# A change to a kernel

A Trainium2 kernel in raw Bass. Each change is traced through the code before it is run; then its result is given, and at the end why.

## The inputs

From the reference program:

~~~python
D_MODEL = 1024
BATCH = 1
SEQ = 512
DEPTH = 2
HEAD_DIM = 64
N_HEADS = D_MODEL // HEAD_DIM
SB_HEADS = N_HEADS // 2
NSA_HEADS = N_HEADS - SB_HEADS
NSA_KV_GROUPS = 2
FOX_HEADS = N_HEADS
CMP_LEN = 32
CMP_STRIDE = 16
SEL_LEN = 64
SEL_TOP = 16
WINDOW = 512
N_BRANCH = 3
Q_BLOCK = 128
ROPE_THETA = 500000.0
ROT_DIM = HEAD_DIM // 4
D_FF = 256 * ((8 * D_MODEL // 3 + 255) // 256)
CONV_WIDTH = 3
NORM_EPS = 1e-6
N_EVEN = (DEPTH + 1) // 2
N_ODD = DEPTH // 2
SB_W = SB_HEADS * HEAD_DIM
NSA_QW = NSA_HEADS * HEAD_DIM
NSA_KVW = NSA_KV_GROUPS * HEAD_DIM
EVEN_SPLITS = (SB_W, SB_W, SB_W, NSA_QW) + (NSA_KVW,) * 6 + (NSA_HEADS * N_BRANCH,)
EVEN_IN = sum(EVEN_SPLITS)
FOX_W = FOX_HEADS * HEAD_DIM
ODD_SPLITS = (FOX_W, FOX_W, FOX_W, FOX_HEADS)
ODD_IN = sum(ODD_SPLITS)
N_ATT_HEADS = 8
ATT_W = N_ATT_HEADS * HEAD_DIM
N_IDX_HEADS = 4
IDX_DIM = HEAD_DIM
INDEX_TOPK_MAX = 256
D_SSM = D_MODEL
SSM_HEAD_DIM = 64
N_SSM_HEADS = D_SSM // SSM_HEAD_DIM
N_GROUPS = 2
def setup_inputs(seed=0):
    out = dict(first_inputs(seed))
    for name, value in second_inputs(seed + 1).items():
        if name != "x":
            out[name + "_2"] = value
    return out
def setup_inputs(seed=0):
    import zlib
    import numpy as np
    out = dict(_drawn_inputs(seed))
    spreads = {}
    factors = {'attn_norm': 3.016,
     'ev_cmp_pos_k': 8.0,
     'ffn_conv_b': 3.983,
     'final_norm': 2.742,
     'b_ada_2': 2.801,
     'norm_g_2': 3.016,
     'conv_b_2': 8.0,
     'd_skip_2': 3.855,
     'ssm_norm_g_2': 4.88}
    for name, (base, spread) in spreads.items():
        noise = np.random.default_rng([zlib.crc32(name.encode()), seed]).standard_normal(out[name].shape)
        drawn = base * np.exp(spread * noise) if base else spread * noise
        out[name] = jnp.asarray(drawn.astype(out[name].dtype))
    for name, factor in factors.items():
        out[name] = (out[name] * factor).astype(out[name].dtype)
    return out
~~~

## The kernel

This version passes the check below. Parts that the changes do not touch are left out, as marked.

~~~python
# ... lines 1 to 3 stand in the diff
from concourse import mybir
F32 = mybir.dt.float32
F32R = mybir.dt.float32r
BF16 = mybir.dt.bfloat16
ALU = mybir.AluOpType
ACT = mybir.ActivationFunctionType
AX = mybir.AxisListType
P = 128
D = 1024
KD = D // P
SEQ = 512
NT = SEQ // P
DH = 64
# ... lines 17 to 23 left out
NCMP = 31
CMP_LEN = 32
CMP_STRIDE = 16
TOPK = 128
RAW = 5
# ... lines 29 to 34 stand in the diff
    return [(layer, j // KD, j % KD) for j in range(first, first + (2 if n < 2 else 1))]
def stream():
    tiles = []
    def full(name, layer, cols):
        for k in range(KD):
            tiles.append((name, layer, k * P, cols))
    def proj(name, layer, start, width):
        for i in range(0, width, P):
            full(name, layer, list(range(start + i, start + min(i + P, width))))
    def tall(name, layer, kt, first=0):
# ... lines 45 to 56 left out
    sq, sk, sv, nq, kc, vc, ksl, vsl, kwn, vwn, g = 0, 512, 1024, 1536, 2048, 2176, 2304, 2432, 2560, 2688, 2816
# ... lines 58 to 76 left out
        for part in range(3):
# ... lines 78 to 103 left out
def vec_layout():
    at, n = {}, 0
# ... lines 106 to 114 left out
        at[name, layer] = n
# ... lines 116 to 132 left out
def constants():
# ... lines 134 to 147 left out
    def rope(rot, theta, pos):
        half = rot // 2
# ... lines 150 to 185 left out
    put(b, CB, "strictT", np.where(i[:, None] >= i[None, :], NEG, 0.0))
    put(b, CB, "cmp", np.repeat(np.where(seen, 0.0, NEG)[:, :, None, :], 4, axis=2))
    sn = np.zeros((96, 16), np.float32)
    for q in range(3):
# ... lines 190 to 195 stand in the diff
    def __getitem__(self, at):
        p, part, k, f = at
        return self.parts[part][p, k, f]
class Signal:
    def __init__(self, sem, known, final=False):
        self.sem, self.known, self.count, self.at = sem, known or {}, 0, {}
        self.final = final
    def mark(self, key=None, n=1):
        self.count += n
        assert key is None or key not in self.at, key
        self.at[key] = self.count
        return self.sem, n
# ... lines 208 to 227 stand in the diff
def build(nc, ins, out, known=None, final=False):
    stream_of, x_in, vec_in, cf_in, cb_in, rot_in = ins
    tiles = stream()
    kinds = ["PE" if t[0].startswith("ev_cmp") else "DVE" if t[0] == "w_ada_2" else "split" for t in tiles[::KD]]
    place = np.cumsum([k == "split" for k in kinds]) - 1
    splits = [p for p, k in enumerate(kinds) if k == "split"]
    ada_panel = dict(zip([st for l in range(2) for n in range(FC) for st in ada_steps(l, n)],
                         [p for p, k in enumerate(kinds) if k == "DVE"]))
    n_tiles = stream_of.shape[0] * KD
    with ExitStack() as ctx:
        def sb(name, shape, dt=F32):
            return ctx.enter_context(nc.sbuf_tensor(name, shape, dt))
# ... lines 240 to 252 left out
        arena_r = nc.alloc_sbuf_tensor_at("arena_r", [P, ARENA], F32R, offset=arena_at)
        psum = [ctx.enter_context(nc.psum_tensor(f"bank{i}", [P, SEQ], F32)) for i in range(NBANK)]
        mean_bank = ctx.enter_context(nc.psum_tensor("mean_bank", [P, SEQ], F32))
# ... lines 256 to 263 stand in the diff
        const_landed = ctx.enter_context(nc.semaphore("const_landed"))
        out_stored = ctx.enter_context(nc.semaphore("out_stored"))
        def cst(name):
            o, w = CF[name]
            return cf[:, o:o + w]
        def cstb(name):
            o, w = CB[name]
            return cb[:, o:o + w]
# ... lines 272 to 274 left out
        class Area:
            def __init__(self, base=0):
                self.at = base
            def take(self, *shape):
                n = int(np.prod(shape))
                a = arena[:, self.at:min(self.at + n, ARENA)]
                self.at += n
                assert self.at <= ARENA, self.at
                if len(shape) == 2:
                    a = a.rearrange("p (a b) -> p a b", a=shape[0])
                elif len(shape) == 3:
                    a = a.rearrange("p (a b c) -> p a b c", a=shape[0], b=shape[1])
                return a
            def take_r(self, *shape):
                at = self.at
                self.take(int(np.prod(shape)))
                a = arena_r[:, at:self.at]
                if len(shape) == 2:
                    return a.rearrange("p (a b) -> p a b", a=shape[0])
                return a.rearrange("p (a b c) -> p a b c", a=shape[0], b=shape[1])
            def take16(self, n):
                a = arena[:, self.at:self.at + n // 2].bitcast(BF16)
                self.at += n // 2
                return a
        ident = cst("ident")
        identb = cstb("ident")
        tile_no = [0]
        def mm(pe, *args, done=None, ends=None, **kw):
            i = pe.matmul(*args, **kw)
            if done is not None:
                i.then_inc(*filled.mark(done))
                if ends is not None:
                    filled.at["panel", ends] = filled.count
            elif ends is not None:
                i.then_inc(*filled.mark(("panel", ends)))
            return i
        def tp(pe, *args, done=None):
            i = pe.transpose(*args)
            if done is not None:
                i.then_inc(*filled.mark(done))
            return i
        def landed(eng, panel):
            eng.wait_ge(panel_landed[panel % RAW], 16 * (panel // RAW + 1))
# ... lines 318 to 330 left out
        def pe_linear(pe, key, n, rhs, rows, ready):
            bank = banks.take(pe, (key, n))
            for k in range(rows):
# ... lines 334 to 336 left out
                last = k == rows - 1
                mm(pe, bank[:, :], lhsT=hi, rhs=rhs[:, 0, k, :], start=(k == 0), stop=False)
                mm(pe, bank[:, :], lhsT=hi, rhs=rhs[:, 1, k, :], start=False, stop=False)
                mm(pe, bank[:, :], lhsT=lo, rhs=rhs[:, 0, k, :], start=False, stop=last,
                   done=(key, n) if last else None, ends=ends)
            banks.panel_of[key, n] = (tile_no[0] - 1) // KD
        def pe_turn(pe, key, n, src, width=P):
            pe.wait_ge(*act_made[key, "T", n])
            bank = banks.take(pe, (key, "nat", n))
            for t in range(NT):
                tp(pe, bank[:, t * width:(t + 1) * width], src[0:width, t * P:(t + 1) * P], ident[0:width, 0:width],
                   done=(key, "nat", n) if t == NT - 1 else None)
        def turned_bank(key, n, width=P):
# ... lines 350 to 385 left out
        def act_square(act, key, src, k, waits):
# ... lines 387 to 390 left out
            act.activation(hv[:, k % 4, :], src[:, k, :], ACT.Square).then_inc(*act_made.mark((key, "sq", k)))
        def pe_mean(pe, key, k):
            pe.wait_ge(*act_made[key, "sq", k])
            mm(pe, mean_bank[:, :], lhsT=cst("mean_d"), rhs=hv[:, k % 4, :], start=(k == 0), stop=(k == KD - 1),
               done=(key, "m", k))
        def dve_inverse(dve, key, r, bank, last):
            dve.wait_ge(*filled[last])
            dve.tensor_scalar(r, bank, EPS, None, ALU.add).then_inc(*dve_made.mark((key, "eps")))
# ... lines 399 to 403 left out
        def norm(key, gain, free=None, mod=None, to_x=False):
# ... lines 405 to 419 left out
            def dve_part(dve):
# ... lines 421 to 424 left out
                for k in range(KD + 1):
# ... lines 426 to 433 left out
                    if k and not to_x:
# ... lines 435 to 438 left out
                        else:
                            dve.wait_ge(*act_made[(key, j), "hi"])
                            dve.scalar_tensor_tensor(out=lo, in0=hv[:, j % 4, :], scalar=mod[1](j),
                                                     in1=hi.bitcast(F32), op0=ALU.add, op1=ALU.subtract)\
                               .then_inc(*dve_made.mark(((key, j), "lo")))
# ... lines 444 to 450 stand in the diff
                for w in ready:
                    pe.wait_ge(*w)
# ... lines 453 to 459 stand in the diff
                           done=None if extra else (key, "s", i))
                        for j, (a, b, c, w) in enumerate(extra):
                            for wt in w:
                                pe.wait_ge(*wt)
                            mm(pe, bank[:, c:c + b.shape[-1]], lhsT=a, rhs=b, start=False, stop=j == len(extra) - 1,
                               done=(key, "s", i) if j == len(extra) - 1 else None)
                    if 2 <= i < M + 2:
                        j = i - 2
# ... lines 468 to 474 stand in the diff
                    if i >= 3:
                        j = i - 3
# ... lines 477 to 488 stand in the diff
                        if i >= 3:
                            act.wait_ge(*filled[key, "t", i - 3])
# ... lines 491 to 497 stand in the diff
                        if j >= 3:
                            act.wait_ge(*filled[key, "o", j - 3])
# ... lines 500 to 505 stand in the diff
                        W = maps[i]["width"]
                        dve.wait_ge(*filled[key, "s", i])
                        if i >= 3:
                            dve.wait_ge(*act_made[key, "p", i - 3])
                        dve.tensor_reduce(mx(i), banks[key, "s", i][:, 0:W], AX.X, ALU.max, negate=True)\
                           .then_inc(*dve_made.mark((key, "max", i)))
                    if 1 <= i < M + 1:
                        j = i - 1
                        dve.wait_ge(*act_made[key, "p", j])
                        dve.reciprocal(sm(j), sm(j)).then_inc(*dve_made.mark((key, "inv", j)))
# ... lines 516 to 519 left out
                    if 2 <= i < M + 2 and not on_act[i - 2]:
# ... lines 521 to 527 left out
                        banks.drain((key, "t", j), "dve_made")
                    if i >= 3:
# ... lines 530 to 534 left out
                        if m["add"] is not None:
                            dve.wait_ge(*m["add"])
                            dve.scalar_tensor_tensor(out=m["out"], in0=o, scalar=sm(j), in1=m["out"], op0=ALU.mult,
                                                     op1=ALU.add).then_inc(*dve_made.mark((key, "out", j)))
                        else:
# ... lines 540 to 545 stand in the diff
                for w in waits:
                    pe.wait_ge(*w)
                for k in range(n):
                    bank = banks.take(pe, (key, k))
                    for t in range(NT):
                        tp(pe, bank[:, t * P:(t + 1) * P], src[:, t, k * P:(k + 1) * P], ident,
                           done=(key, k) if t == NT - 1 else None)
            def act_part(act):
                for w in free:
                    act.wait_ge(*w)
                for k in range(0, n, 2):
                    act.wait_ge(*filled[key, k])
                    act.activation(dst[:, k, :], banks[key, k][:, :], ACT.Copy).then_inc(*act_made.mark((key, k)))
                    banks.drain((key, k), "act_made")
            def dve_part(dve):
                for w in free:
                    dve.wait_ge(*w)
                for k in range(1, n, 2):
                    dve.wait_ge(*filled[key, k])
                    dve.tensor_copy(dst[:, k, :], banks[key, k][:, :]).then_inc(*dve_made.mark((key, k)))
                    banks.drain((key, k), "dve_made")
# ... lines 567 to 569 left out
        def turned_parts(key, src, dst, waits):
            def pe_part(pe):
                for w in waits:
                    pe.wait_ge(*w)
                for k in range(KD):
                    bank = banks.take(pe, (key, k))
                    for t in range(NT):
                        tp(pe, bank[:, t * P:(t + 1) * P], src[:, t, k * P:(k + 1) * P], ident,
                           done=(key, k) if t == NT - 1 else None)
# ... lines 579 to 582 left out
            def dve_part(dve):
                for k in range(KD):
                    dve_lo(dve, dst[:, 0, k, :], dst[:, 1, k, :], banks[key, k][:, :], (key, k))
                    banks.drain((key, k), "dve_made")
# ... lines 587 to 589 left out
        def project(items, ready, rtmp, vt, table=None):
# ... lines 591 to 613 left out
            def act_part(act):
                for i, it in enumerate(items):
# ... lines 616 to 618 left out
                    else:
# ... lines 620 to 622 left out
                        if kind == "turn":
                            j = turns.index(i)
                            if j >= 2:
                                prev = items[turns[j - 2]]
# ... lines 627 to 654 left out
        def item(key, n, kind, dst=None, **kw):
            return dict(key=key, n=n, kind=kind, dst=dst, **kw)
        def back_to_x(key, src, rows, ready, nxt, gate=None):
# ... lines 658 to 670 left out
        def dve_residual(dve, key, gate=None):
            for n in range(KD):
# ... lines 673 to 680 left out
                banks.drain((key, n), "dve_made")
# ... lines 682 to 689 left out
        def dve_conv_taps(dve, key, n, cv, ws):
# ... lines 691 to 699 left out
            banks.drain((key, n), "dve_made")
        def rope_parts(key, n, dst, table, width=SEQ):
# ... lines 702 to 707 left out
            def dve_part(dve, tmp):
                dve.wait_ge(*filled[key, "rot", n])
                dve.tensor_tensor(tmp, banks[key, "rot", n][:, 0:width], sin, ALU.mult)\
                   .then_inc(*dve_made.mark((key, "sin", n)))
                banks.drain((key, "rot", n), "dve_made")
                dve.tensor_tensor(dst, dst, cos, ALU.mult).then_inc(*dve_made.mark((key, "cos", n)))
                dve.wait_ge(*dve_made[key, "cos", n])
                dve.tensor_tensor(dst, dst, tmp, ALU.add).then_inc(*dve_made.mark((key, "roped", n)))
            return pe_part, dve_part
# ... lines 717 to 725 stand in the diff
        x_nat = A.take(NT, D)
        def pe_start(pe):
            pe.wait_ge(x_landed, 16)
            pe.wait_ge(const_landed, 48)
        def all_consts(eng):
            eng.wait_ge(const_landed, 48)
        then(pe=pe_start, act=all_consts, dve=all_consts, pool=all_consts)
        then(turned("x", x_nat, xT, KD, []))
        prog["pe"].append(lambda pe: [pe_mean(pe, "h0", k) for k in range(KD)])
        prog["act"].append(lambda act: [act_square(act, "h0", xT, k, [turned_at("x")(k)]) for k in range(KD)])
        prog["act"].append(lambda act: keep_up(act, "act", ("kvc", 0)))
        prog["dve"].append(lambda dve: keep_up(dve, "dve", ("kvc", 0)))
        then(norm("h0", ("attn_norm", 0)))
        A = Area()
        sq, sk = A.take(4, SEQ), A.take(4, SEQ)
# ... lines 741 to 758 stand in the diff
        items += [item("nq", n, "rope", nq[:, n, :], scale=SCALE) for n in range(4)]
        items += [item("vsw", n, "turn", vsw[:, n, :, :]) for n in range(2)]
        items += [item("gates", 0, "turn", gates, width=24, func=ACT.Sigmoid)]
        items += [item("sk", n, "copy", sk[:, n, :]) for n in range(4)]
        items += [item("sq", n, "copy", sq[:, n, :], scale=SCALE) for n in range(4)]
        items += [item("sv", n, "turn", sv[:, :, n * P:(n + 1) * P]) for n in range(4)]
        def dve_rot(dve):
            dve.wait_ge(rot_landed, 16)
        then(dve=dve_rot)
        then(project(items, h_at("h0"), rtmp, vt, ROPE8))
        def dve_kin(dve):
            for n, name in enumerate(("pos_k", "pos_v")):
                dve.wait_ge(*act_made["kvc", n])
                o = VEC[name, 0]
                pos = vec[:, o:o + CMP_LEN].rearrange("p (l c) -> p l c", c=1).to_broadcast([P, CMP_LEN, NCMP])
                for half in range(2):
                    ls = slice(half * CMP_STRIDE, (half + 1) * CMP_STRIDE)
                    first = half * CMP_STRIDE
                    src = kvc[:, n, first:first + NCMP * CMP_STRIDE].rearrange("p (c l) -> p l c", l=CMP_STRIDE)
                    dve.tensor_tensor(kin[:, n, ls, :], src, pos[:, ls, :], ALU.add)\
                       .then_inc(*dve_made.mark(("kin", n, half)))
        then(dve=dve_kin)
        rope_c = rope_parts("kcr", 0, kcr[:, 0:NCMP], ("perm8", cst("cosc"), cst("sinc")), NCMP)
        def pe_compress(pe):
            for n in range(2):
                for half in range(2):
                    pe.wait_ge(*dve_made["kin", n, half])
# ... lines 786 to 792 left out
        def act_compress(act):
# ... lines 794 to 796 left out
            banks.drain(("cmp", 0), "act_made")
            act.wait_ge(*filled["cmp", 1])
            act.activation(vcn[0:NCMP, :], banks["cmp", 1][0:NCMP, 0:P], ACT.Copy).then_inc(*act_made.mark("vcn"))
            banks.drain(("cmp", 1), "act_made")
        def dve_compress(dve):
            rope_c[1](dve, rtmp[:, 0, 0:NCMP])
        then(pe=pe_compress, act=act_compress, dve=dve_compress)
# ... lines 804 to 806 left out
        def pe_cmp(pe):
            pe.wait_ge(*dve_made["kcr", "roped", 0])
            pe.wait_ge(*dve_made["nq", "roped", 3])
            pe.wait_ge(*act_made["vcn"])
            for qt in range(NT):
# ... lines 812 to 819 left out
                for half in range(2):
                    bank = banks.take(pe, ("ct", qt, half))
                    for j in range(4):
                        h = 4 * half + j
                        tp(pe, bank[0:32, j * P:(j + 1) * P], cpx[:, 32 * h:32 * h + 32], ident,
                           done=("ct", qt, half) if j == 3 else None)
                bank = banks.take(pe, ("co", qt))
                for h in range(8):
# ... lines 828 to 830 left out
                    mm(pe, bank[:, h * DH:(h + 1) * DH], lhsT=cpt[0:NCMP, h // 4, (h % 4) * P:(h % 4 + 1) * P],
                       rhs=vcn[0:NCMP, g * DH:(g + 1) * DH], start=True, stop=True,
                       done=("co", qt) if h == 7 else None)
        def act_cmp(act):
            for qt in range(NT):
                act.wait_ge(*dve_made["csub", qt, 1])
                act.activation(cpx, cpx, ACT.Exp).then_inc(*act_made.mark(("cexp", qt)))
                for half in range(2):
                    act.wait_ge(*filled["ct", qt, half])
                    if qt:
                        act.wait_ge(*filled["co", qt - 1])
                    act.activation(cpt[0:32, half, :], banks["ct", qt, half][0:32, :], ACT.Copy)\
                       .then_inc(*act_made.mark(("cpt", qt, half)))
                    banks.drain(("ct", qt, half), "act_made")
        def dve_cmp(dve):
            for qt in range(NT):
                if qt:
                    dve.wait_ge(*filled["ct", qt - 1, 1])
                for g in range(2):
# ... lines 850 to 858 left out
                    banks.drain(("cs", qt, g), "dve_made")
# ... lines 860 to 862 left out
                dve.tensor_tensor(by_head(cpx), by_head(cpx), seen, ALU.mult).then_inc(*dve_made.mark(("c01", qt)))
                dve.wait_ge(*dve_made["c01", qt])
                dve.tensor_reduce(den, by_head(cpx), AX.X, ALU.add).then_inc(*dve_made.mark(("cden", qt)))
# ... lines 866 to 868 left out
                dve.tensor_tensor(den, den, dzero, ALU.add).then_inc(*dve_made.mark(("cd1", qt)))
# ... lines 870 to 872 left out
                if qt == 0:
                    dve.wait_ge(*act_made["gates", "turned", 0])
                dve.tensor_tensor(den, den, gates[:, qt, 0:24:3], ALU.mult).then_inc(*dve_made.mark(("cg", qt)))
                dve.wait_ge(*dve_made["cg", qt])
                dve.wait_ge(*filled["co", qt])
                dve.tensor_tensor(onat[:, qt, 512:1024].rearrange("p (h c) -> p h c", h=8),
                                  by_head(banks["co", qt][:, :]),
                                  den.rearrange("p (h c) -> p h c", c=1).to_broadcast([P, 8, DH]), ALU.mult)\
                   .then_inc(*dve_made.mark(("cout", qt)))
                banks.drain(("co", qt), "dve_made")
        then(pe=pe_cmp, act=act_cmp, dve=dve_cmp)
        def small_cols(base, i, n=3):
            return small[:, base + i % n:base + i % n + 1]
        maps = []
        for b in range(2):
            for h in range(8):
                g, c = divmod(h, 4)
                r = slice(DH * g, DH * g + DH)
                for qt in range(NT):
                    W = (qt + 1) * P
                    maps.append(dict(
                        q=nq[r, c, qt * P:W], k=ksw[r, b, 0:W], width=W,
                        masks=[(identb, cstb("causal"), qt * P, ())],
                        v=lambda t, b=b, g=g: vsw[:, b, t, g * DH:(g + 1) * DH],
# ... lines 897 to 986 stand in the diff
        then(back_to_x("mix0", oT, KD, lo_of("ot0"), "f0"))
        csil, mod, gsc = small[:, 64:72], small[:, 80:128], small[:, 128:144]
        prog["act"].insert(1, lambda act: act.activation(csil, vec[:, VEC["c", 0]:VEC["c", 0] + KD], ACT.Silu)
                           .then_inc(*act_made.mark("csil")))
        def ffn(layer, nxt, hfree, arena_free):
            key = f"f{layer}"
            then(norm(key, ("ffn_norm", layer), hfree))
            A = Area()
# ... lines 995 to 1020 left out
            def dve_mod(dve, l, b):
# ... lines 1022 to 1026 left out
                banks.drain(("mod", l, b), "dve_made")
# ... lines 1028 to 1036 left out
            def parts(first):
# ... lines 1038 to 1094 left out
        then(act=act_rot)
        then(norm("h1", ("attn_norm", 1), filled[("f0", "b"), FC - 1]))
        A = Area()
# ... lines 1098 to 1101 left out
        rest, rest2 = PT1[:, 0, :], PT1[:, 1, :]
# ... lines 1103 to 1139 left out
        items = [item("f", 0, "own", do=dve_f)]
# ... lines 1141 to 1143 left out
        then(act=lambda act: act.wait_ge(*filled[("f0", "y"), KD - 1]), dve=lambda dve: dve.wait_ge(*filled[("f0", "y"), KD - 1]))
        then(project(items, h_at("h1"), None, vt1))
        then(act=act_f, dve=dve_cum)
        maps = []
# ... lines 1148 to 1163 left out
        then(act=lambda act: [act_square(act, "L0h", xT, k, [dve_made["xn", "scaled", k]]) for k in range(KD)],
             pe=lambda pe: [pe_mean(pe, "L0h", k) for k in range(KD)])
        ROPE32 = ("perm32", rot[:, 0, :], rot[:, 1, :])
        def block2(l, nxt, hfree, arena_free):
# ... lines 1168 to 1188 left out
            onat = A.take(NT, 512)
            Pb = A.take(3, SEQ)
            rtmp = relu = Area(A.at).take(2, SEQ)
            PT = A.take(3, SEQ)
# ... lines 1193 to 1198 left out
            items = [item(K + "qi", n, "rope", qi[:, n, :]) for n in range(2)]
# ... lines 1200 to 1417 left out
            def dve_ssd(dve):
# ... lines 1419 to 1433 left out
                for g in range(2):
                    dve.wait_ge(*act_made[K + "cb", g])
                    c3 = cbt[:, g, :].rearrange("p (t w) -> p t w", t=NT)
                    tri = cst("causalT").rearrange("p (t w) -> p t w", t=1).to_broadcast([P, NT, P])
# ... lines 1438 to 1445 left out
                for t in range(NT - 1):
# ... lines 1447 to 1453 left out
                    for g in range(2):
# ... lines 1455 to 1459 left out
                        else:
                            dve.wait_ge(*act_made[K + "cd"])
                            dve.wait_ge(*dve_made[K + "st", t - 1, g])
                            prev = st[:, t - 1, g * 512:(g + 1) * 512].rearrange("p (h c) -> p h c", h=8)
# ... lines 1464 to 1507 left out
            at = A.at
# ... lines 1509 to 1559 left out
            def pe_gn(pe):
                for g in range(2):
                    bank = banks.take(pe, (K + "gn", "mean", g))
                    for j in range(4):
                        pe.wait_ge(*act_made[K + "gn", "sq", 4 * g + j])
                        mm(pe, bank[:, :], lhsT=cst("mean_g"), rhs=sq2[:, 4 * g + j, :], start=(j == 0), stop=(j == 3),
                           done=(K + "gn", "mean", g) if j == 3 else None)
# ... lines 1567 to 1607 left out
            def dve_merge(dve):
                for n in range(0, KD, 2):
                    for m in (n, n + 1):
                        keep_up(dve, "dve", (K + "ya", m))
                    for m in (n, n + 1):
                        keep_up(dve, "dve", (K + "gls", m))
                        for j, key in enumerate(("ya", "ys")):
# ... lines 1615 to 1618 left out
                            banks.drain((K + key, m), "dve_made")
                        dve.wait_ge(*pool_made[K + "mg", m])
                        dve_lo(dve, mg[:, 0, m, :], mg[:, 1, m, :], sg[:, m % 2, 0, :], (K + "mg", m))
            def pool_merge(pool):
                for n in range(KD):
                    for j in range(2):
                        pool.wait_ge(*dve_made[K + "tg", n, j])
                    pool.tensor_tensor(sg[:, n % 2, 0, :], sg[:, n % 2, 0, :], sg[:, n % 2, 1, :], ALU.add)\
                        .then_inc(*pool_made.mark((K + "mg", n)))
# ... lines 1628 to 1632 left out
        A = Area()
        y_nat = A.take(NT, D)
        def pe_back(pe):
            for k in range(KD):
                pe.wait_ge(*dve_made["fin", "scaled", k])
            for t in range(NT):
                for half in range(2):
                    bank = banks.take(pe, ("back", t, half))
                    for j in range(4):
                        tp(pe, bank[:, j * P:(j + 1) * P], xT[:, half * 4 + j, t * P:(t + 1) * P], ident,
                           done=("back", t, half) if j == 3 else None)
        def act_back(act):
            act.wait_ge(*filled["L1out", KD - 1])
            for t in range(NT):
# ... lines 1647 to 1649 left out
                banks.drain(("back", t, 0), "act_made")
# ... lines 1651 to 1654 left out
        def dve_back(dve):
            for t in range(NT):
# ... lines 1657 to 1659 left out
                banks.drain(("back", t, 1), "dve_made")
        then(pe=pe_back, act=act_back, dve=dve_back)
# ... lines 1662 to 1664 left out
        def _(sp):
            for i in range(n_panels):
                if i >= RAW:
                    old = i - RAW
                    kind = kinds[old]
                    sp.wait_ge(*(dve_made["w_lo", old] if kind == "split" else filled["panel", old] if kind == "PE"
                                 else dve_made["ada panel", old]))
                sp.dma_start(ring[:, i % RAW, :, :].rearrange("p k w -> p (k w)"), stream_of[i])\
                  .then_inc(panel_landed[i % RAW], 16)
        @block.scalar
        def _(act):
            act.dma_start(x_nat, x_in.rearrange("(t p) d -> p t d", p=P)).then_inc(x_landed, 16)
            act.dma_start(vec[:, :], vec_in).then_inc(const_landed, 16)
            act.dma_start(cf[:, :], cf_in).then_inc(const_landed, 16)
# ... lines 1679 to 1699 stand in the diff
    assert len(tiles) % KD == 0
    a = np.zeros((len(tiles) // KD, P, KD, P), np.float32)
    for t, (name, layer, row, cols) in enumerate(tiles):
        w = inputs[name][layer]
        d = a[t // KD, :, t % KD, :]
        if isinstance(cols, str):
# ... lines 1706 to 1740 left out
def kernel(**inputs):
# ... lines 1742 to 1748 left out
    def program(known, final=False):
        nc = bacc.Bacc("TRN2", target_bir_lowering=False, num_devices=1)
        ins = [nc.dram_tensor(n + "_dram", a.shape, mybir.dt.from_np(a.dtype), kind="ExternalInput").ap()
               for n, a in arrays.items()]
        out = nc.dram_tensor("out_dram", (SEQ, D), F32, kind="ExternalOutput").ap()
        return nc, build(nc, ins, out, known, final)
    _, known = program(None)
    _, known = program(known)
    nc, _ = program(known, final=True)
    r = run(nc, [{n + "_dram": a for n, a in arrays.items()}], core_ids=[0])
    return np.asarray(r.results[0]["out_dram"]).reshape(1, SEQ, D)
~~~

## The check

Each version is built for the chip and then run in the instruction-level simulator with its race detector on. The run must end, and the outputs must be finite and agree with the reference within bounds. A version can fail by a data race, a semaphore race, a deadlock, NaN or inf, wrong values, a read of memory that it has not written, or a refusal by the build. The simulator fills memory that was never written with NaN and refuses most reads of bytes that still belong to an earlier tile.

## Change 1, to the kernel above

~~~diff
--- before.py
+++ after.py
@@ -1,3 +1,4 @@
+from collections.abc import Iterator
 from contextlib import ExitStack
 import numpy as np
 import concourse.bass as bass
@@ -29,6 +30,7 @@
 PARTS = 3
 ARENA = 22850
 NBANK = 7
+ALL_BANKS = tuple(range(NBANK))
 LAYERS = 2
 def ada_steps(layer, n):
     first = 2 * n if n < 2 else n + 2
@@ -190,6 +192,20 @@
         sn[32 * q + np.arange(16), np.arange(16)] = -1.0
     put(b, CB, "selneg", sn)
     return f, b, rot
+def finish(steps):
+    if isinstance(steps, Iterator):
+        for _ in steps:
+            pass
+def alternate(order, *parts):
+    def program(functions):
+        def run(eng):
+            steps = [f(eng) if f else iter(()) for f in functions]
+            for i in order:
+                next(steps[i], None)
+            for rest in steps:
+                finish(rest)
+        return run
+    return [program(functions) for functions in zip(*parts)]
 class Pair:
     def __init__(self, hi, lo):
         self.parts = hi, lo
@@ -208,20 +224,22 @@
     def __getitem__(self, key):
         return self.sem, self.known.get(key, 1) if not self.final else self.known[key]
 class Banks:
-    def __init__(self, aps, signals, order, drained, panel_of):
-        self.aps, self.signals = aps, signals
-        self.number = {key: n for n, key in enumerate(order or [])}
-        self.known, self.order, self.drained = drained, [], {}
-        self.last_panel, self.panel_of = panel_of, {}
-    def take(self, pe, key):
-        n = len(self.order)
-        self.order.append(key)
-        if n >= NBANK:
-            name, count = self.known.get(self.order[n - NBANK]) if self.known else (next(iter(self.signals)), 1)
+    def __init__(self, places, signals, known):
+        self.places, self.signals, self.known = places, signals, known or {}
+        self.at, self.drained, self.last, self.turn, self.panel_of = {}, {}, {}, {}, {}
+        self.last_panel = self.known.get("panel_of")
+    def take(self, pe, key, pool=ALL_BANKS):
+        n = self.turn.get(pool, 0)
+        self.turn[pool] = n + 1
+        place = pool[n % len(pool)]
+        if place in self.last:
+            name, count = self.known["drained"][self.last[place]] if self.known else (next(iter(self.signals)), 1)
             pe.wait_ge(self.signals[name].sem, count)
-        return self.aps[n % NBANK]
+        self.last[place] = key
+        self.at[key] = place
+        return self.places[place]
     def __getitem__(self, key):
-        return self.aps[self.number[key] % NBANK if self.number else 0]
+        return self.places[self.known["at"][key] if self.known else 0]
     def drain(self, key, name):
         self.drained[key] = (name, self.signals[name].count)
 SIGNALS = ["bank_filled", "act_made", "dve_made", "pool_made"]
@@ -256,8 +274,11 @@
         signals = {name: Signal(ctx.enter_context(nc.semaphore(name)), known and known["signals"][name], final)
                    for name in SIGNALS}
         filled, act_made, dve_made, pool_made = (signals[n] for n in SIGNALS)
-        banks = Banks(psum, signals, known and known["order"], known and known["drained"],
-                      known and known["panel_of"])
+        places = dict(enumerate(psum))
+        places["half"] = mean_bank[:, 0:SEQ // 2]
+        for i in range(4):
+            places["eighth", i] = mean_bank[:, SEQ // 2 + i * DH:SEQ // 2 + (i + 1) * DH]
+        banks = Banks(places, signals, known)
         panel_landed = [ctx.enter_context(nc.semaphore(f"panel_landed{i}")) for i in range(RAW)]
         rot_landed = ctx.enter_context(nc.semaphore("rot_landed"))
         x_landed = ctx.enter_context(nc.semaphore("x_landed"))
@@ -444,7 +465,7 @@
             return act_part, pe_part, dve_part
         def h_at(key):
             return lambda k: dve_made[(key, k), "lo"]
-        def softmax_maps(key, maps, Pb, PT, mx, sm, ready, deferred=None):
+        def softmax_maps(key, maps, Pb, PT, mx, sm, ready, two=ALL_BANKS, out=ALL_BANKS):
             M = len(maps)
             on_act = [i % 2 == 0 for i in range(M)]
             def pe_part(pe):
@@ -453,7 +474,7 @@
                 for i in range(M + 3):
                     if i < M:
                         m = maps[i]
-                        bank = banks.take(pe, (key, "s", i))
+                        bank = banks.take(pe, (key, "s", i), two)
                         W = m["width"]
                         extra = m["masks"]
                         mm(pe, bank[:, 0:W], lhsT=m["q"], rhs=m["k"], start=True, stop=not extra,
@@ -468,7 +489,7 @@
                         m = maps[j]
                         n = m["width"] // P
                         pe.wait_ge(*act_made[key, "p", j])
-                        bank = banks.take(pe, (key, "t", j))
+                        bank = banks.take(pe, (key, "t", j), two)
                         for t in range(n):
                             tp(pe, bank[:, t * P:(t + 1) * P], Pb[:, j % 3, t * P:(t + 1) * P], ident,
                                done=(key, "t", j) if t == n - 1 else None)
@@ -477,12 +498,13 @@
                         m = maps[j]
                         n = m["width"] // P
                         pe.wait_ge(*(act_made if on_act[j] else dve_made)[key, "pt", j])
-                        bank = banks.take(pe, (key, "o", j))
+                        bank = banks.take(pe, (key, "o", j), out)
                         for t in range(n):
                             mm(pe, bank[:, 0:DH], lhsT=PT[:, j % 3, t * P:(t + 1) * P], rhs=m["v"](t), start=(t == 0),
                                stop=(t == n - 1), done=(key, "o", j) if t == n - 1 else None)
+                    yield
             def act_part(act):
-                for i in range(M + 2):
+                for i in range(M + 3):
                     if i < M:
                         W = maps[i]["width"]
                         act.wait_ge(*dve_made[key, "max", i])
@@ -491,7 +513,7 @@
                         act.activation(Pb[:, i % 3, 0:W], banks[key, "s", i][:, 0:W], ACT.Exp, bias=mx(i),
                                        accum_out=sm(i)).then_inc(*act_made.mark((key, "p", i)))
                         banks.drain((key, "s", i), "act_made")
-                    if i >= 2 and on_act[i - 2]:
+                    if 2 <= i < M + 2 and on_act[i - 2]:
                         j = i - 2
                         W = maps[j]["width"]
                         act.wait_ge(*filled[key, "t", j])
@@ -500,6 +522,7 @@
                         act.activation(PT[:, j % 3, 0:W], banks[key, "t", j][:, 0:W], ACT.Copy)\
                            .then_inc(*act_made.mark((key, "pt", j)))
                         banks.drain((key, "t", j), "act_made")
+                    yield
             def dve_part(dve):
                 for i in range(M + 3):
                     if i < M:
@@ -540,6 +563,7 @@
                             dve.tensor_scalar(m["out"], o, sm(j), None, ALU.mult)\
                                .then_inc(*dve_made.mark((key, "out", j)))
                         banks.drain((key, "o", j), "dve_made")
+                    yield
             return act_part, pe_part, dve_part
         def turned(key, src, dst, n, waits, free=()):
             def pe_part(pe):
@@ -717,9 +741,8 @@
         prog = {"act": [], "pe": [], "dve": [], "pool": []}
         def then(parts=None, **kw):
             if parts is not None:
-                prog["act"].append(parts[0])
-                prog["pe"].append(parts[1])
-                prog["dve"].append(parts[2])
+                for e, f in zip(("act", "pe", "dve", "pool"), parts):
+                    prog[e].append(f)
             for e, f in kw.items():
                 prog[e].append(f)
         A = Area()
@@ -741,18 +764,21 @@
         sv = A.take(NT, 512)
         nq = A.take(4, SEQ)
         onat = A.take(NT, D)
-        nsa_at = A.at
-        kvc = A.take(2, SEQ)
         ksw = A.take(2, SEQ)
         vsw = A.take(2, NT, P)
         gates = A.take(NT, 24)
         kcr = A.take(32)
         vcn = A.take(P)
-        rtmp = A.take(2, SEQ)
-        cpx, cpt = A.take(256), A.take(2, SEQ)
-        vt = A.take(2, SEQ)
-        kin = Area(A.at).take(2, CMP_LEN, NCMP)
+        B = Area(A.at)
+        kvc = B.take(2, SEQ)
+        kin = B.take(2, CMP_LEN, NCMP)
+        rtmp = B.take(2, SEQ)
+        cpx, cpt = B.take(256), B.take(2, SEQ)
+        vt = B.take(2, SEQ)
         Pb, PT = A.take(3, SEQ), A.take(3, SEQ)
+        def lower(area):
+            return [area.take((NT - kt) * P) for kt in range(NT)]
+        za, sp, aa = lower(A), lower(A), lower(A)
         ROPE8 = ("perm8", rot[:, 0, :], rot[:, 1, :])
         items = [item("kvc", n, "copy", kvc[:, n, :]) for n in range(2)]
         items += [item("ksw", n, "rope", ksw[:, n, :]) for n in range(2)]
@@ -897,90 +923,103 @@
                         out=onat[:, qt, 512 + h * DH:512 + (h + 1) * DH],
                         gate=gates[:, qt, 3 * h + 1 + b:3 * h + 2 + b],
                         add=dve_made["cout", qt] if b == 0 else dve_made["nsa", "out", h * NT + qt]))
-        then(softmax_maps("nsa", maps, Pb, PT, lambda i: small_cols(32, i), lambda i: small_cols(36, i, 6),
-                          [dve_made["vsw", "turned", 1], dve_made["nq", "roped", 3]]))
-        A = Area(nsa_at)
-        za = A.take(2, SEQ)
-        sp = A.take(2, NT, SEQ)
-        aa = A.take(NT, SEQ)
+        nsa = softmax_maps("nsa", maps, Pb, PT, lambda i: small_cols(32, i), lambda i: small_cols(36, i, 6),
+                           [dve_made["vsw", "turned", 1], dve_made["nq", "roped", 3], dve_made["cout", NT - 1]],
+                           (4, 5, 6), tuple(("eighth", i) for i in range(4)))
+        SB, STEPS = 8, 8
+        def from_kt(bank, kt):
+            return bank[:, kt * P:SEQ]
         def pe_sb(pe):
             pe.wait_ge(*dve_made["sv", "turned", 3])
-            def scores(h):
+            def scores(h, kt):
                 r = slice(DH * (h % 2), DH * (h % 2) + DH)
-                for kt in range(NT - 1, -1, -1):
-                    bank = banks.take(pe, ("z", h, kt))
-                    mm(pe, bank[:, kt * P:SEQ], lhsT=sk[r, h // 2, kt * P:(kt + 1) * P], rhs=sq[r, h // 2, kt * P:SEQ],
-                       start=True, stop=True, done=("z", h, kt))
-            def sums(h):
-                for kt in range(NT - 1, -1, -1):
-                    bank = banks["z", h, kt]
-                    pe.wait_ge(*pool_made["sp", h, kt])
-                    mm(pe, bank[:, kt * P:(kt + 1) * P], lhsT=identb, rhs=cstb("strictT"), start=False, stop=False,
-                       skip_group_check=True)
-                    mm(pe, bank[:, kt * P:SEQ], lhsT=cst("tri"), rhs=sp[:, h % 2, kt, kt * P:SEQ], start=False,
-                       stop=(kt == NT - 1), skip_group_check=True, done=("r", h, kt) if kt == NT - 1 else None)
-                    for jt in range(kt + 1, NT):
-                        mm(pe, bank[:, jt * P:SEQ], lhsT=cst("nones"), rhs=sp[:, h % 2, jt, jt * P:SEQ], start=False,
-                           stop=(jt == NT - 1), skip_group_check=True, done=("r", h, kt) if jt == NT - 1 else None)
-            def values(h):
-                for kt in range(NT):
+                bank = banks.take(pe, ("z", h, kt), (kt,))
+                mm(pe, from_kt(bank, kt), lhsT=sk[r, h // 2, kt * P:(kt + 1) * P], rhs=sq[r, h // 2, kt * P:SEQ],
+                   start=True, stop=True, done=("z", h, kt))
+            def sums(h, kt):
+                bank = banks["z", h, kt]
+                pe.wait_ge(*pool_made["sp", h, kt])
+                mm(pe, bank[:, kt * P:(kt + 1) * P], lhsT=identb, rhs=cstb("strictT"), start=False, stop=False,
+                   skip_group_check=True)
+                for jt in range(kt, NT):
+                    mm(pe, from_kt(bank, jt), lhsT=cst("tri" if jt == kt else "nones"), rhs=sp[jt], start=False,
+                       stop=(jt == NT - 1), skip_group_check=True, done=("r", h, kt) if jt == NT - 1 else None)
+            def values(h, first):
+                for kt in range(first + 2):
                     pe.wait_ge(*act_made["a", h, kt])
-                bank = banks.take(pe, ("so", h))
-                for qt in range(NT):
+                bank = banks.take(pe, ("so", h), ("half",)) if first == 0 else banks["so", h]
+                for qt in (first, first + 1):
                     for kt in range(qt + 1):
-                        mm(pe, bank[:, qt * DH:(qt + 1) * DH], lhsT=aa[:, kt, qt * P:(qt + 1) * P],
+                        mm(pe, bank[:, qt * DH:(qt + 1) * DH], lhsT=aa[kt][:, (qt - kt) * P:(qt - kt + 1) * P],
                            rhs=sv[:, kt, h * DH:(h + 1) * DH], start=(kt == 0), stop=(kt == qt),
                            done=("so", h) if (qt, kt) == (NT - 1, NT - 1) else None)
-            scores(0)
-            for h in range(8):
-                sums(h)
-                if h + 1 < 8:
-                    scores(h + 1)
-                values(h)
+            for step in range(SB * STEPS + 4):
+                h, r = divmod(step, STEPS)
+                if h < SB and r < NT:
+                    scores(h, NT - 1 - r)
+                if h < SB and r >= 5:
+                    for kt in ((3, 2), (1,), (0,))[r - 5]:
+                        sums(h, kt)
+                if h and r in (1, 2):
+                    values(h - 1, 2 * (r - 1))
+                yield
         def act_sb(act):
-            act.wait_ge(*filled["nsa", "o", 63])
-            for h in range(8):
-                for kt in range(NT - 1, -1, -1):
-                    b = kt % 2
-                    z = banks["z", h, kt][:, kt * P:SEQ]
-                    t = za[:, b, kt * P:SEQ]
-                    act.wait_ge(*filled["z", h, kt])
-                    if h or kt < NT - 2:
-                        prev = (h, kt + 2) if kt + 2 < NT else (h - 1, kt - 2)
-                        act.wait_ge(*dve_made["sp0", prev[0], prev[1]])
-                    act.activation(t, z, ACT.Abs).then_inc(*act_made.mark(("z1", h, kt)))
-                    act.wait_ge(*act_made["z1", h, kt])
-                    act.activation(t, t, ACT.Exp, scale=-1.0).then_inc(*act_made.mark(("z2", h, kt)))
-                    act.wait_ge(*act_made["z2", h, kt])
-                    act.activation(t, t, ACT.Ln, bias=1.0).then_inc(*act_made.mark(("z3", h, kt)))
-                for kt in range(NT - 1, -1, -1):
-                    act.wait_ge(*filled["r", h, kt])
-                    if h:
-                        act.wait_ge(*filled["so", h - 1])
-                    act.activation(aa[:, kt, kt * P:SEQ], banks["z", h, kt][:, kt * P:SEQ], ACT.Exp)\
-                       .then_inc(*act_made.mark(("a", h, kt)))
-                    banks.drain(("z", h, kt), "act_made")
+            def head(h, kt):
+                act.wait_ge(*filled["z", h, kt])
+                if h:
+                    act.wait_ge(*dve_made["sp0", h - 1, kt])
+                act.activation(za[kt], from_kt(banks["z", h, kt], kt), ACT.Abs).then_inc(*act_made.mark(("z1", h, kt)))
+                act.wait_ge(*act_made["z1", h, kt])
+                act.activation(za[kt], za[kt], ACT.Exp, scale=-1.0).then_inc(*act_made.mark(("z2", h, kt)))
+            def weights(h, kt):
+                act.wait_ge(*filled["r", h, kt])
+                if h:
+                    act.wait_ge(*filled["so", h - 1])
+                act.activation(aa[kt], from_kt(banks["z", h, kt], kt), ACT.Exp).then_inc(*act_made.mark(("a", h, kt)))
+                banks.drain(("z", h, kt), "act_made")
+            for step in range(SB * STEPS + 4):
+                h, r = divmod(step, STEPS)
+                if h and r == 0:
+                    weights(h - 1, 0)
+                if h < SB and r < NT:
+                    head(h, NT - 1 - r)
+                if h < SB and r == 4:
+                    for kt in range(NT - 1, -1, -1):
+                        act.wait_ge(*act_made["z2", h, kt])
+                        act.activation(za[kt], za[kt], ACT.Ln, bias=1.0).then_inc(*act_made.mark(("z3", h, kt)))
+                if h < SB and r >= 6:
+                    for kt in ((3, 2), (1,))[r - 6]:
+                        weights(h, kt)
+                yield
         def dve_sb(dve):
-            for h in range(8):
-                for kt in range(NT - 1, -1, -1):
-                    dve.wait_ge(*act_made["z3", h, kt])
-                    if h >= 2:
-                        dve.wait_ge(*filled["r", h - 2, 0])
-                    dve.scalar_tensor_tensor(out=sp[:, h % 2, kt, kt * P:SEQ], in0=banks["z", h, kt][:, kt * P:SEQ],
-                                             scalar=0.0, in1=za[:, kt % 2, kt * P:SEQ], op0=ALU.max, op1=ALU.add)\
-                       .then_inc(*dve_made.mark(("sp0", h, kt)))
-                dve.wait_ge(*filled["so", h])
-                dve.tensor_copy(onat[:, :, h * DH:(h + 1) * DH],
-                                banks["so", h][:, 0:NT * DH].rearrange("p (t c) -> p t c", t=NT))\
-                   .then_inc(*dve_made.mark(("sbout", h)))
-                banks.drain(("so", h), "dve_made")
+            for step in range(SB * STEPS + 4):
+                h, r = divmod(step, STEPS)
+                if h < SB and r == 4:
+                    for kt in range(NT - 1, -1, -1):
+                        dve.wait_ge(*act_made["z3", h, kt])
+                        if h:
+                            dve.wait_ge(*filled["r", h - 1, 0])
+                        dve.scalar_tensor_tensor(out=sp[kt], in0=from_kt(banks["z", h, kt], kt), scalar=0.0,
+                                                 in1=za[kt], op0=ALU.max, op1=ALU.add)\
+                           .then_inc(*dve_made.mark(("sp0", h, kt)))
+                if h and r == 3:
+                    o = h - 1
+                    dve.wait_ge(*filled["so", o])
+                    dve.tensor_copy(onat[:, :, o * DH:(o + 1) * DH],
+                                    banks["so", o][:, 0:NT * DH].rearrange("p (t c) -> p t c", t=NT))\
+                       .then_inc(*dve_made.mark(("sbout", o)))
+                    banks.drain(("so", o), "dve_made")
+                yield
         def pool_sb(pool):
-            for h in range(8):
-                for kt in range(NT - 1, -1, -1):
-                    pool.wait_ge(*dve_made["sp0", h, kt])
-                    d = sp[:, h % 2, kt, kt * P:(kt + 1) * P]
-                    pool.tensor_tensor(d, d, cst("strict"), ALU.mult).then_inc(*pool_made.mark(("sp", h, kt)))
-        then(pe=pe_sb, act=act_sb, dve=dve_sb, pool=pool_sb)
+            for step in range(SB * STEPS + 4):
+                h, r = divmod(step, STEPS)
+                if h < SB and r == 4:
+                    for kt in range(NT - 1, -1, -1):
+                        pool.wait_ge(*dve_made["sp0", h, kt])
+                        d = sp[kt][:, 0:P]
+                        pool.tensor_tensor(d, d, cst("strict"), ALU.mult).then_inc(*pool_made.mark(("sp", h, kt)))
+                yield
+        then(alternate([0, 1] * (SB * STEPS + 4), (act_sb, pe_sb, dve_sb, pool_sb), (*nsa, None)))
         oT = Area().take_r(2, KD, SEQ)
         then(act=lambda act: keep_up(act, "act", ("mix0", 0)), dve=lambda dve: keep_up(dve, "dve", ("mix0", 0)))
         then(turned_parts("ot0", onat, oT, [dve_made["sbout", 7], dve_made["nsa", "out", 63]]))
@@ -1679,21 +1718,21 @@
             act.dma_start(cb[:, :], cb_in).then_inc(const_landed, 16)
             act.dma_start(rot[:, :, :].rearrange("p a b -> p (a b)"), rot_in[:, 0:2 * SEQ]).then_inc(rot_landed, 16)
             for part in prog["act"]:
-                part(act)
+                finish(part(act))
         @block.tensor
         def _(pe):
             for part in prog["pe"]:
-                part(pe)
+                finish(part(pe))
         @block.vector
         def _(dve):
             for part in prog["dve"]:
-                part(dve)
+                finish(part(dve))
         @block.gpsimd
         def _(pool):
             for part in prog["pool"]:
-                part(pool)
+                finish(part(pool))
     assert tile_no[0] == n_tiles, (tile_no[0], n_tiles)
-    return {"signals": {n: dict(s.at) for n, s in signals.items()}, "order": list(banks.order),
+    return {"signals": {n: dict(s.at) for n, s in signals.items()}, "at": dict(banks.at),
             "drained": dict(banks.drained), "panel_of": dict(banks.panel_of)}
 def pack_stream(inputs):
     tiles = stream()
~~~

### Trace

1. Hunks in order.
- Import of `Iterator`; `ALL_BANKS` = (0..6).
- `finish`, `alternate`: generators are drained or interleaved per engine.
- `Banks`: rotation per `pool`, reuse wait per `place`; `known` carries "at".
- `places`: banks 0..6, "half" = `mean_bank[:, 0:256]`, ("eighth", i) = `mean_bank[:, 256+64i : 320+64i]`.
- `softmax_maps`: pools `two` ("s", "t") and `out` ("o"); yields; ACT loop to M+3; `deferred` dropped.
- `then` zips up to four engines.
- Arena: `kvc`, `kin`, `rtmp`, `cpx`, `cpt`, `vt` in `B`, aliasing `Pb`, `PT`, `za`, `sp`, `aa`.
- NSA on banks 4, 5, 6 and the eighths, with a new wait on ("cout", 3); stick-breaking rewritten as 68 steps on banks 0..3 and "half"; both interleaved.
- Engine loops call `finish`; `build` returns "at".

2. `alternate`. `zip` pairs (act_sb, nsa act), (pe_sb, nsa pe), (dve_sb, nsa dve), (pool_sb, None), the order `then` expects. M = 64, so NSA yields 67 times, SB 68; `next(..., None)` absorbs the end. Each engine issues SB0, N0, SB1, N1 and so on. `finish` ignores lists and instructions.

3. Arena, in floats from `A.at` after `vcn`. `B`: kvc 0..1024, kin 1024..2016, rtmp 2016..3040, cpx 3040..3296, cpt 3296..4320, vt 4320..5344. `A`: Pb 0..1536, PT 1536..3072, za 3072..4352, sp 4352..5632, aa 5632..6912. Base: sq, sk 4096, sv 2048, nq 2048, onat 4096, ksw 1024, vsw 1024, gates 96, kcr 32, vcn 128 = 14592; end 21504 ≤ 22850, 5384 bytes spare.
- Does `za` overwrite `cpx`/`cpt` early? The first Abs waits `filled["z", 0, 3]`, a count above ("co", 3) and the ("ct", ...) transposes; matmuls complete in program order, as the Trainium skill, "PSUM — Partial Sum Buffer", states. DVE's `cpx` reads, the `tensor_reduce` marked ("cden", 3) included, come before ("cout", 3), the drain of ("co", 3), for which PE waits when `scores(0, 3)` takes the same bank 3. Closed by that wait.
- `Pb` over `kin`: the Exp follows ("max", 0), which follows ("s", 0), after `pe_compress` and ("cout", 3).
- `sp` over `vt`: the readers of `vt` are in left-out lines.

4. Bank reuse. The first take of banks 0..6 under the new pools waits `drained[self.last[place]]`; `last` is shared across pools, so earlier and later `ALL_BANKS` takes are covered. Pool (4, 5, 6) order: s0(4), s1(5), s2(6), t0(4), s3(5), t1(6), s4(4), t2(5). From trip 3 on, s_i needs t_{i-4} or s drained in an earlier trip: s4 on bank 4 needs t0, copied in trip 2; t2 on bank 5 needs s3, drained by ACT in trip 3. All waits point backwards.

5. Deadlock in SB. PE step 5, `sums(0,3)`, waits ("sp", 0, 3), made by ACT, DVE, Pool in step 4. ACT step 6 waits ("r", 0, 3) from PE step 5. Step 8: `scores(1,3)` needs ("a", 0, 3) from ACT step 6; ACT does `weights(0,0)` after PE step 7. Step 9: `values(0,0)` waits ("a",0,0) and ("a",0,1), from steps 8 and 7. Step 11: DVE copies ("so", 0), marked in PE step 10. Step 14: `weights(1,3)` waits ("so", 0). Last: steps 65, 66, 67 finish head 7. No wait points forward in step order, so the streams end.

6. Single buffers. `za[kt]` rewrite waits ("sp0", h-1, kt); `sp[kt]` rewrite waits ("r", h-1, 0), the last reader, since `sums(h,0)` reads all four; `aa[kt]` waits ("so", h-1). Shapes: `sp[jt]` is (4-jt)·128 wide, equal to `from_kt(bank, jt)`. On bank kt: Abs read, DVE read after ("z3"), PE write after ("sp"), Exp after ("r"): one chain.

7. `mean_bank` now holds five places in one 2 KiB bank, all on 128 partitions. Is any access to one place ordered against accesses to another? `take` waits only on `self.last[place]`.
- PE trip 3: `banks.take(pe, (key, "o", 0), out)` gives eighth 0, columns 256..320, no wait; marks ("nsa", "o", 0).
- DVE trip 3 reads it (`o`, by `banks.drain((key, "o", j), "dve_made")`) and marks ("out", 0).
- PE then runs SB step 4 (nothing for PE at r = 4), trip 4: s4, t2, then o1 into eighth 1, columns 320..384. Its waits: drain of t0 (ACT, trip 2), `act_made["p", 2]`, drain of s3 (ACT, after ("max", 3), which DVE issues before ("out", 0)), and `dve_made["pt", 1]`.
- ("pt", 1) is marked in DVE trip 3 in the block `2 <= i < M + 2 and not on_act[i - 2]`, before the block `if i >= 3` that reads o0. Its count is below that of ("out", 0).
So nothing orders PE's write of o1 after DVE's read of o0: the very wait that releases PE fires just as DVE starts that read. The Trainium skill, "PSUM — Partial Sum Buffer", states that a TensorE write and a VectorE read on one bank and quadrant collide even at disjoint columns, and that guards go by bank. The pattern repeats on every odd map: o3 against o2, up to o63 against o62.

8. "half" has the same gap. DVE step 11 copies `banks["so", 0][:, 0:256]` after ("so", 0); PE trip 10 writes o7 right behind `values(0, 2)`, waiting only ("pt", 7) and the drain of o3, both earlier than ("sbout", 0). PE write against DVE read, same bank.

9. Written-bits. Each `start=True` in `mean_bank` clears the bits of the whole bank. Every group, "o" or (so, qt), is issued contiguously with no `yield` inside, and data of finished groups stays. Values survive. The "z" banks are private between `scores` and `sums`, so the `start=False` adds land on set bits.

10. Remaining. `mean_bank` before: the h0 mean read precedes the normalised input that all projections wait on. After: `pe_mean` of "f0" follows `turned_parts`, which waits ("sbout", 7) and ("nsa", "out", 63). The removed `act.wait_ge(*filled["nsa", "o", 63])` guarded an alias that no longer exists. Other callers of `softmax_maps` are left out, so a use of `deferred` cannot be seen.

11. Weighing. No deadlock, space fault or accumulation fault appears in the printed lines. The unordered PE write and DVE read in `mean_bank` is absent of any wait on every schedule and is first met at o1 against o0, then dozens of times. The forecast is a failure as a PSUM bank conflict, a data race.

Verdict before the run: it fails with a data race (chance of passing: 14 in 100).

### Result

The version failed with a data race.

~~~text
PsumBankConflict: PSUM bank conflict (core 0): PE WRITE(mean_bank) and the earlier DVE READ(mean_bank) both use PSUM bank 7, partitions 0-31, and nothing orders them: the earlier instruction is DVE instruction #132 and engine PE is only synchronized with DVE instructions through #131.
Prior Instruction I-18004 : DVE TensorScalarPtr wait:S[dve_made]>=87 out=[dt.float32@arena_set+8704:[[22850, 128], [1, 64]]] in=[dt.float32@mean_bank_set+256:[[512, 128], [1, 64]], dt.float32@small_set+36:[[256, 128], [1, 1]], dt.float32@arena_set+8704:[[22850, 128], [1, 64]]] op0=AluOpType.mult reverse0=False op1=AluOpType.add reverse1=False apply_transpose=False is_tensor_scalar_addr=False is_scalar_tensor_tensor=True is_tensor_tensor_scan=False negate_second_output=False  update:S[dve_made]++1
Current Instruction I-5544 :  PE Matmult wait:S[dve_made]>=131 out=[dt.float32@mean_bank_set+320:[[512, 128], [1, 64]]] in=[dt.float32@arena_set+13312:[[22850, 128], [1, 64]], dt.float32@arena_set+16640:[[22850, 128], [1, 128]]] start_tensor_calc=True stop_tensor_calc=False tile_size=(128, 128) tile_position=(0, 0) 
~~~

## Trying a fix

Steps 7 and 8 found this. DVE #132 reads o0 at `mean_bank` column 256; PE writes o1 at 320 after `dve_made` 131, the ("pt", 1) count. PE needs the latest finished group's read count before each group; the `("so", h)` copy must then precede that trip's "o" read.

~~~diff
--- before.py
+++ after.py
@@ -229,4 +229,11 @@
         self.at, self.drained, self.last, self.turn, self.panel_of = {}, {}, {}, {}, {}
         self.last_panel = self.known.get("panel_of")
+        self.shared = None
+    def share(self, pe, key, ends=True):
+        if self.shared is not None:
+            name, count = self.known["drained"][self.shared] if self.known else (next(iter(self.signals)), 1)
+            pe.wait_ge(self.signals[name].sem, count)
+        if ends:
+            self.shared = key
     def take(self, pe, key, pool=ALL_BANKS):
         n = self.turn.get(pool, 0)
@@ -499,4 +506,6 @@
                         n = m["width"] // P
                         pe.wait_ge(*(act_made if on_act[j] else dve_made)[key, "pt", j])
+                        if out != ALL_BANKS:
+                            banks.share(pe, (key, "o", j))
                         bank = banks.take(pe, (key, "o", j), out)
                         for t in range(n):
@@ -948,4 +957,5 @@
                 for kt in range(first + 2):
                     pe.wait_ge(*act_made["a", h, kt])
+                banks.share(pe, ("so", h), first != 0)
                 bank = banks.take(pe, ("so", h), ("half",)) if first == 0 else banks["so", h]
                 for qt in (first, first + 1):
@@ -1003,5 +1013,5 @@
                                                  in1=za[kt], op0=ALU.max, op1=ALU.add)\
                            .then_inc(*dve_made.mark(("sp0", h, kt)))
-                if h and r == 3:
+                if h and r == 2:
                     o = h - 1
                     dve.wait_ge(*filled["so", o])
~~~

Every PE group in `mean_bank` now follows the previous finished group's DVE read, and a half-written ("so", h) is not waited for. With the copy at r == 2, trip 10 on PE waits a copy that DVE issues in step 10, before its own trip 10, so no wait is circular. No space is added. What remains is a fault in left-out lines, or an alias race in the new arena that the first fault hid. Chance of passing: 80 in 100.

The patched version passed the check.

The pass bears out the bank-wide ordering; the patched version was not run on a chip. It cures the fault: each NSA ("o", j) group after o0 and each `("so", h)` group gets a real wait. "Every PE group in `mean_bank`" holds for `pe_mean` through other waits: `pe_mean` does not call `share`. PE writes no longer overlap pending reads there. No run tested the `r == 2` hunk alone.

## Why change 1 failed

The deciding rule is in the message and in the Trainium skill, "PSUM — Partial Sum Buffer": two engines on one bank and quadrant collide even at disjoint columns. The page reports status 1004 and mostly wrong reads when they overlap, so a run on a chip in which the two overlapped would go wrong too (not run).

In the earlier kernel each ("o", j) took a whole bank from the rotation, behind its last holder's drain.

The trace in hindsight. Step 7 decided it. Its "every odd map" is incomplete: o2's waits (("pt", 2), ("p", 3), drains of t1 and s4) do not cover ("out", 1) either.

Step 8 is false in "waiting only ("pt", 7) and the drain of o3": trip 10 also waits ("p", 8) and the drains of t6 and s9. Its pair is likely wrong: DVE trip 10 likely reads o7 before step 11's copy (that wait is left out), so the exposed write is o8, trip 11.

Step 3's offsets in `B` are false from `kin` on: `B.take(2, CMP_LEN, NCMP)` takes 2·32·31 = 1984 floats, not 992, so `kin` ends at 3008, `rtmp` at 4032, `cpx` at 4288, `cpt` at 5312 and `vt` at 6336, and `vt` lies under `aa` (5632..6912) as well as under `sp`; the end at 21504 stands. Step 3's `cpx` and `vt` checks and step 10's `deferred` rested on left-out lines. The build settles `deferred`; the pass of the patched version clears the aliases in the simulator only.

To carry over. When a change splits one PSUM bank into column ranges handed out as separate buffers, check that any two accesses to the bank by different engines among TensorE, VectorE and ScalarE on the same quadrants are ordered, also when they are in different ranges. Here that means a TensorE write into one range against a VectorE read of another. A reuse wait kept per range does not give that order.
